# A change to a kernel

A Trainium2 kernel in raw Bass. Each change is traced through the code before it is run; then its result is given, and at the end why.

## The inputs

From the reference program:

~~~python
D_MODEL = 1024
BATCH = 1
SEQ = 512
DEPTH = 2
DEC_BATCH = 1
DEC_SEQ = 32
PAST_LEN = 256
CHUNK = 64
N_A_LAYERS = DEPTH // 2
N_B_LAYERS = DEPTH - N_A_LAYERS
CONV_CH = D_MODEL
CONV_WIDTH = 31
N_HEADS = 16
QK_NOPE = 64
QK_ROPE = 32
V_HEAD = 64
KV_LORA = 256
Q_LORA = 512
ROPE_THETA = 10000.0
QBLOCK = 128
NORM_EPS = 1e-6
ATTN_SCALE = 1.0 / math.sqrt(QK_NOPE + QK_ROPE)
kernel_name = 'yoco_conformer_conv_mla_stream_step'
_drawn_inputs = setup_inputs
def setup_inputs(seed: int = 0) -> dict:
    key = jax.random.key(seed)
    ks = jax.random.split(key, 24)
    f32 = jnp.float32
    nrm = lambda k, shape, fan: jax.random.normal(k, shape, f32) * (fan ** -0.5)
    gain = lambda k, shape: 1.0 + 0.05 * jax.random.normal(k, shape, f32)
    small = lambda k, shape: 0.02 * jax.random.normal(k, shape, f32)
    return {
        'x_prompt': jax.random.normal(ks[0], (BATCH, SEQ, D_MODEL), f32),
        'x_sample': jax.random.normal(ks[1], (DEC_BATCH, DEC_SEQ, D_MODEL), f32),
        'state_conv': jax.random.normal(ks[2], (N_A_LAYERS, DEC_BATCH, CONV_WIDTH - 1, CONV_CH), f32),
        'cache_kv_latent': jax.random.normal(ks[3], (DEC_BATCH, PAST_LEN, KV_LORA), f32),
        'cache_k_rope': jax.random.normal(ks[4], (DEC_BATCH, PAST_LEN, QK_ROPE), f32),
        'g_pre': gain(ks[5], (DEPTH, D_MODEL)),
        'g_post': gain(ks[6], (DEPTH, D_MODEL)),
        'w_a_in': nrm(ks[7], (N_A_LAYERS, D_MODEL, 3 * CONV_CH), D_MODEL),
        'w_a_dw': nrm(ks[8], (N_A_LAYERS, CONV_WIDTH, CONV_CH), CONV_WIDTH),
        'b_a_dw': small(ks[9], (N_A_LAYERS, CONV_CH)),
        'g_a_ln': gain(ks[10], (N_A_LAYERS, CONV_CH)),
        'b_a_ln': small(ks[11], (N_A_LAYERS, CONV_CH)),
        'w_a_out': nrm(ks[12], (N_A_LAYERS, CONV_CH, D_MODEL), CONV_CH),
        'g_kv_in': gain(ks[13], (D_MODEL,)),
        'w_kv_a': nrm(ks[14], (D_MODEL, KV_LORA + QK_ROPE), D_MODEL),
        'g_kv_a': gain(ks[15], (KV_LORA,)),
        'w_kv_b': nrm(ks[16], (KV_LORA, N_HEADS * (QK_NOPE + V_HEAD)), KV_LORA),
        'w_b_in': nrm(ks[17], (N_B_LAYERS, D_MODEL, Q_LORA + N_HEADS * V_HEAD), D_MODEL),
        'g_q_a': gain(ks[18], (N_B_LAYERS, Q_LORA)),
        'w_q_b': nrm(ks[19], (N_B_LAYERS, Q_LORA, N_HEADS * (QK_NOPE + QK_ROPE)), Q_LORA),
        'w_b_out': nrm(ks[20], (N_B_LAYERS, N_HEADS * V_HEAD, D_MODEL), N_HEADS * V_HEAD),
    }
def setup_inputs(seed=0):
    import zlib
    import numpy as np
    out = dict(_drawn_inputs(seed))
    spreads = {}
    factors = {}
    for name, (base, spread) in spreads.items():
        noise = np.random.default_rng([zlib.crc32(name.encode()), seed]).standard_normal(out[name].shape)
        drawn = base * np.exp(spread * noise) if base else spread * noise
        out[name] = __import__('jax').numpy.asarray(drawn.astype(out[name].dtype))
    for name, factor in factors.items():
        out[name] = (out[name] * factor).astype(out[name].dtype)
    return out
~~~

## The kernel

This version passes the check below. Parts that the changes do not touch are left out, as marked.

~~~python
from contextlib import ExitStack
import concourse.bass as bass
from concourse import mybir
F32 = mybir.dt.float32
F32R = mybir.dt.float32r
BF16 = mybir.dt.bfloat16
ALU = mybir.AluOpType
ACT = mybir.ActivationFunctionType
AX_X = mybir.AxisListType.X
P = 128
D = 1024
KD = D // P
SEQ, DEC, PAST = 512, 32, 256
T = SEQ + DEC
HB = T // 2
NB = 2
LORA = 256
KL = LORA // P
QL = 512
KQ = QL // P
HEADS, NOPE, ROPE, VH = 16, 64, 32, 64
# ... lines 22 to 24 left out
SKEYS = KEYS - SEQ
WIDTH = 31
HIST = WIDTH - 1
VCOLS = HIST + SEQ + HIST + DEC
CCOLS = VCOLS - HIST
# ... lines 30 to 32 left out
NEG = -1e30
STAGES = 5
RING = 16
POOL_TAPS = 7
PADDS = POOL_TAPS - 1
LAST_DVE_TAPS, PE_TAPS = 13, 10
# ... lines 39 to 44 stand in the diff
U_Q = U_KV + KD
U_Z = U_Q + KD
U_G = U_Z + 2 * KD
GU = KQ + KL
U_BO = U_G + NG * GU
UNITS = U_BO + 2 * KD
# ... lines 51 to 94 left out
V_BDW = V_DW + 8 * WIDTH
# ... lines 96 to 113 left out
def build(nc, x_t, state_t, ckv_t, ckr_t, w_in, w_ao, w_kv, w_bi, w_qb, w_kb, w_bo, vecs_d, cc_d, ss_d, krs_d,
          y_out, conv_out, c_out, kr_out):
    ctx = ExitStack()
    with ctx:
        def sem(name):
            return ctx.enter_context(nc.semaphore(name))
        def keep(name, shape, dt=F32, side="left"):
            return ctx.enter_context(nc.sbuf_tensor(name, shape, dt, side=side))
        def region(side, *specs):
            st = ExitStack()
            return st, [st.enter_context(nc.sbuf_tensor(n, s, d, side=side)) for n, s, d in specs]
        xT = keep("xT", [P, KD, T])
        zs = keep("zs", [P, KD, T])
# ... lines 127 to 133 left out
        ones = keep("ones", [P, P])
        warm = keep("warm", [1, 1])
        mean_b = keep("mean_b", [P, T])
        rstd_b = keep("rstd_b", [P, T])
        var_b = keep("var_b", [P, T])
        early = keep("early", [1, P], BF16)
        neg = keep("neg", [1, CHUNK], BF16)
        negmax = keep("negmax", [P, 2, 2])
        rowmax = keep("rowmax", [P, 2, 2])
        rowsum = keep("rowsum", [P, 2, 2])
        rinv = keep("rinv", [P, 2, 2])
        sq = keep("sq", [P, 4, HB], F32, "right")
# ... lines 146 to 155 stand in the diff
        c_hi = keep("c_hi", [P, KL, KEYS], F32R, "right")
        c_lo = keep("c_lo", [P, KL, KEYS], F32R, "right")
        right, (qa, cf, kr_ps) = region("right", ("qa", [P, KQ, T], F32), ("cf", [P, KL, KEYS], F32),
                                        ("kr_ps", [2 * ROPE, HB], F32))
        right.close()
        left.close()
        left, (kT, probs, qT, vt, ident) = region(
# ... lines 163 to 165 left out
        right, (pT, rope_a, rope_r) = region(
            "right", ("pT", [P, 2, 512], F32), ("rope_a", [P, 2, HB], F32), ("rope_r", [P, 2, T], F32))
        right.close()
        left.close()
        right, (fsq,) = region("right", ("fsq", [P, NB, 6, HB], F32))
        right.close()
        left, (o_hi, o_lo, btop_hi, btop_lo) = region(
            "left", ("o_hi", [P, KD, T], F32R), ("o_lo", [P, KD, T], F32R),
            ("btop_hi", [P, 8, 512], F32R), ("btop_lo", [P, 8, 512], F32R))
        left.close()
# ... lines 176 to 181 stand in the diff
        stage_in = [sem(f"stage_in{i}") for i in range(STAGES)]
        conv_out_done, rope_moved, krows_in, outs_done = (
            sem("conv_out_done"), sem("rope_moved"), sem("krows_in"), sem("outs_done"))
# ... lines 185 to 191 stand in the diff
        p_evac, psq_done, c_hi_done, qn_hi_done = sem("p_evac"), sem("psq_done"), sem("c_hi_done"), sem("qn_hi_done")
        g_evac_act, exp_done, pt_evac_act = sem("g_evac_act"), sem("exp_done"), sem("pt_evac_act")
        oo_hi, f_evac, fsq_done = sem("oo_hi"), sem("f_evac"), sem("fsq_done")
        const_set, dve_self, var_done, rstd_done = sem("const_set"), sem("dve_self"), sem("var_done"), sem("rstd_done")
        scaled = sem("scaled")
        u_full, u_lo = sem("u_full"), sem("u_lo")
        tap_done, y_ready = sem("tap_done"), sem("y_ready")
        ln_norm, yz_full = sem("ln_norm"), sem("yz_full")
        h_done, xn_full, xn_lo_dve = sem("h_done"), sem("xn_full"), sem("xn_lo_dve")
        xsum_done = sem("xsum_done")
        osum_done, hsum_done, qsum_done, fsum_done = sem("osum_done"), sem("hsum_done"), sem("qsum_done"), sem("fsum_done")
        kr_done, c_full, qn_full = sem("kr_done"), sem("c_full"), sem("qn_full")
        g_evac_dve, rope_done, max_done, prob_done, pt_evac_dve, att_done = (
            sem("g_evac_dve"), sem("rope_done"), sem("max_done"), sem("prob_done"), sem("pt_evac_dve"), sem("att_done"))
        oo_lo, y_done = sem("oo_lo"), sem("y_done")
        pool_self, y_done_pool = sem("pool_self"), sem("y_done_pool")
        pool_set, lo_done, v_done, padd_done = sem("pool_set"), sem("lo_done"), sem("v_done"), sem("padd_done")
        yz_lo, xn_lo, c_lo_done, qn_lo_done = sem("yz_lo"), sem("xn_lo"), sem("c_lo_done"), sem("qn_lo_done")
        xstat_done, mt_done, ystat_done, ymean_done, o_done, ostat_done, hstat_done = (
            sem("xstat_done"), sem("mt_done"), sem("ystat_done"), sem("ymean_done"), sem("o_done"), sem("ostat_done"), sem("hstat_done"))
        ptap_done = sem("ptap_done")
        p_done, pstat_done, g_done = sem("p_done"), sem("pstat_done"), sem("g_done")
        scores_done, pt_done, pv_done, f_done, fstat_done = (
            sem("scores_done"), sem("pt_done"), sem("pv_done"), sem("f_done"), sem("fstat_done"))
        def blk(b):
# ... lines 217 to 222 stand in the diff
            n = unit_cols(u)
            if u >= U_G:
                m = u - U_G
                if m < NG * GU + KD:
                    return rlow_hi[:, m % 8, 0:n], rlow_lo[:, m % 8, 0:n]
                return btop_hi[:, m % 8, 0:n], btop_lo[:, m % 8, 0:n]
            s = u % RING
            if s < 8:
                return rlow_hi[:, s, 0:n], rlow_lo[:, s, 0:n]
            return rtop_hi[:, s - 8, 0:n], rtop_lo[:, s - 8, 0:n]
        def wait_slot(act, u):
            if u < RING:
                return
            if u < U_KV:
                act.wait_ge(mt_done, 3 * (u // 8 - 1))
            elif u < U_Q:
                act.wait_ge(o_done, 12)
            elif u < U_Z:
# ... lines 241 to 263 left out
        def scale_unit(dve, u):
# ... lines 265 to 267 left out
            nc.vector.tensor_scalar(raw, raw, vecs[:, gain:gain + 1], None, ALU.mult).then_inc(scaled, 1)
        def hi(act, u):
            act.wait_ge(stage_in[u % STAGES], 16 * (u // STAGES + 1))
            wait_slot(act, u)
            if unit_gain(u) is not None:
                act.wait_ge(scaled, u - U_KV + 1)
            nc.scalar.activation(slot(u)[0], stage[:, u % STAGES, 0:unit_cols(u)], ACT.Copy).then_inc(hi_done, 1)
        def lo(pool, u):
            pool.wait_ge(hi_done, u + 1)
            h, l = slot(u)
            nc.gpsimd.tensor_tensor(l, stage[:, u % STAGES, 0:unit_cols(u)], h.bitcast(F32),
                                    ALU.subtract).then_inc(lo_done, 1)
        def ready(pe, u):
            pe.wait_ge(lo_done, u + 1)
        def mm3(out, w, xh, xl, start, stop):
            wh, wl = w
            nc.tensor.matmul(out, wh, xh, start=start, stop=False)
            nc.tensor.matmul(out, wh, xl, start=False, stop=False)
            return nc.tensor.matmul(out, wl, xh, start=False, stop=stop)
        def cols(w, c, n=P):
            return w[0][:, c:c + n], w[1][:, c:c + n]
        block = ctx.enter_context(nc.Block())
        @block.sync
        def _(sp):
# ... lines 292 to 304 left out
            sp.dma_start(state[:], state_t).then_inc(state_in, 16)
            for j in range(KD):
                for u in range(8 * (j + 1), 8 * (j + 2)):
                    load(u)
                sp.wait_ge(v_done, j + 1)
                sp.dma_start(conv_out[:, j, 0:HIST], v[:, j % 2, SEQ:SEQ + HIST]).then_inc(conv_out_done, 16)
                sp.dma_start(conv_out[:, j, HIST:2 * HIST], v[:, j % 2, VCOLS - HIST:VCOLS]).then_inc(conv_out_done, 16)
# ... lines 312 to 333 left out
            for g in range(NG):
# ... lines 335 to 340 left out
                if g:
                    first = U_G + GU * (g + 1)
# ... lines 343 to 354 left out
            sp.wait_ge(conv_out_done, 32 * KD)
        @block.scalar
        def _(act):
# ... lines 358 to 365 left out
            def sqrt_of(n, b=None):
                s = slice(0, T) if b is None else blk(b)
                act.wait_ge(var_done, n + 1)
                nc.scalar.activation(var_b[:, s], var_b[:, s], ACT.Sqrt).then_inc(sqrt_done, 1)
            for n in range(4):
                xsquare(n)
            hi(act, 0)
            hi(act, 1)
# ... lines 374 to 376 left out
            hi(act, 2)
            hi(act, 3)
            xsquare(6)
            xsquare(7)
            for n in range(2 * KD):
                b, k = divmod(n, KD)
                act.wait_ge(u_full, n + 1)
                nc.scalar.activation(act_hi[:, k, blk(b)], y[:, k, blk(b)], ACT.Copy).then_inc(uhi_done, 1)
                if n < 4:
                    hi(act, 4 + n)
                if n >= KD:
                    hi(act, n)
                if n == 6:
                    sqrt_of(N_IN + 1, 1)
# ... lines 391 to 397 stand in the diff
                act.wait_ge(v_done, j + 1)
                if i >= PRODS:
                    act.wait_ge(padd_done, PADDS * j + max(1, i - PRODS))
                elif j:
# ... lines 402 to 449 stand in the diff
            def evac_o(n):
                b, m = divmod(n, KD)
                act.wait_ge(o_done, n + 1)
                nc.scalar.activation(y[:, m, blk(b)], ps[:, n % 4, 0:HB], ACT.Square).then_inc(osq_done, 1)
                nc.scalar.activation(zs[:, m, blk(b)], ps[:, n % 4, 0:HB], ACT.Copy).then_inc(o_evac, 1)
            def split_yz(n):
                b, k = divmod(n, KD)
                act.wait_ge(yz_full, n + 1)
                nc.scalar.activation(act_hi[:, k, blk(b)], y[:, k, blk(b)], ACT.Copy).then_inc(yz_hi, 1)
# ... lines 459 to 465 stand in the diff
                nc.scalar.activation(y[:, k, blk(b)], y[:, k, blk(b)], ACT.Silu, bias=vecs[:, V_BLN + k:V_BLN + k + 1],
                                     scale=vecs[:, V_GLN + k:V_GLN + k + 1]).then_inc(ln_silu, 1)
                if n >= 1:
                    split_yz(n - 1)
                if n in AO_AFTER:
                    hi(act, U_AO + KD + AO_AFTER.index(n))
# ... lines 472 to 478 left out
            def xn_split(n):
                b, m = divmod(n, KD)
                act.wait_ge(xn_full, n + 1)
                nc.scalar.activation(act_hi[:, m, blk(b)], zs[:, m, blk(b)], ACT.Copy).then_inc(xn_hi, 1)
            def evac_p(p):
                kind, m, b = TASKS3[p]
                src = ps[:, p % 4, 0:HB]
                act.wait_ge(p_done, p + 1)
                if kind == "z":
                    nc.scalar.activation(zs[:, m, blk(b)], src, ACT.Silu).then_inc(p_evac, 1)
                elif kind == "q":
                    nc.scalar.activation(y[:, KL + m, blk(b)], src, ACT.Square).then_inc(psq_done, 1)
                    nc.scalar.activation(qa[:, m, blk(b)], src, ACT.Copy).then_inc(p_evac, 1)
                elif m < KL:
                    nc.scalar.activation(y[:, m, blk(b)], src, ACT.Square).then_inc(psq_done, 1)
                    nc.scalar.activation(cf[:, m, blk(b)], src, ACT.Copy).then_inc(p_evac, 1)
                else:
                    if b:
                        act.wait_ge(kr_done, 1)
                    nc.scalar.activation(kr_ps[:], ps[0:2 * ROPE, p % 4, 0:HB], ACT.Copy).then_inc(p_evac, 1)
# ... lines 499 to 542 left out
            for k in range(KL):
                nc.scalar.activation(c_hi[:, k, T:KEYS], cf[:, k, T:KEYS], ACT.Copy).then_inc(c_hi_done, 1)
# ... lines 545 to 552 left out
            for p in range(ZTASK, len(TASKS3)):
# ... lines 554 to 560 left out
                if C_AT <= i < C_AT + KL:
                    k = i - C_AT
                    act.wait_ge(c_full, k + 1)
                    nc.scalar.activation(c_hi[:, k, 0:T], cf[:, k, 0:T], ACT.Copy).then_inc(c_hi_done, 1)
                if Q_AT <= i < Q_AT + KQ:
                    k = i - Q_AT
                    act.wait_ge(qn_full, k + 1)
                    nc.scalar.activation(qn_hi[:, k, :], qa[:, k, :], ACT.Copy).then_inc(qn_hi_done, 1)
            def gevac(n):
# ... lines 570 to 573 left out
                bank = task_bank(n)
# ... lines 575 to 602 left out
            def pt_evac(i):
# ... lines 604 to 606 left out
                nc.scalar.activation(pT[:, 0, 0:n], ps[:, 4, 0:n], ACT.Copy).then_inc(pt_evac_act, 1)
# ... lines 608 to 617 left out
            def oo_split(n):
                b, k = divmod(n, KD)
                nc.scalar.activation(o_hi[:, k, blk(b)], zs[:, k, blk(b)], ACT.Copy).then_inc(oo_hi, 1)
            def evac_f(n):
# ... lines 622 to 625 left out
                nc.scalar.activation(fsq[:, b, m if m < 6 else m - 4, :], ps[:, n % 4, 0:HB], ACT.Square).then_inc(fsq_done, 1)
                nc.scalar.activation(zs[:, m, blk(b)], ps[:, n % 4, 0:HB], ACT.Copy,
# ... lines 628 to 631 left out
            for i in range(KD):
                hi(act, U_BO + KD + i)
# ... lines 634 to 637 left out
            sqrt_of(N_F + 1, 1)
        @block.vector
        def _(dve):
            self_count = [0]
            def link(ins):
# ... lines 643 to 648 stand in the diff
            nc.vector.memset(ones[:], 1.0).then_inc(const_set, 1)
            def fold(sums, more, got, count, done, after=0):
                dve.wait_ge(got, count)
                if after:
                    dve.wait_ge(done, after)
                nc.vector.tensor_tensor(sums, sums, more, ALU.add).then_inc(done, 1)
            def variance(n, src, count, b=None):
                s = slice(0, T) if b is None else blk(b)
                dst = var_b[:, s] if b is not None else two(var_b[:])
                nc.vector.tensor_scalar(dst, src, 1.0 / count, EPS, ALU.mult, ALU.add).then_inc(var_done, 1)
            def inverse(n, dst, b=None):
                s = slice(0, T) if b is None else blk(b)
                dve.wait_ge(sqrt_done, n + 1)
                nc.vector.reciprocal(dst[:, s], var_b[:, s]).then_inc(rstd_done, 1)
                dve.wait_ge(rstd_done, n + 1)
            def xfold(b, i):
                if i < 4:
                    fold(y[:, 0:2, blk(b)], y[:, 2 * i:2 * i + 2, blk(b)], xsq_done, 4 * b + i + 1, xsum_done,
# ... lines 667 to 674 left out
            def u_split(n):
                b, k = divmod(n, KD)
                dve.wait_ge(uhi_done, n + 1)
                nc.vector.tensor_tensor(act_lo[:, k, blk(b)], y[:, k, blk(b)], act_hi[:, k, blk(b)].bitcast(F32),
                                        ALU.subtract).then_inc(u_lo, 1)
            dve.wait_ge(vecs_in, 16)
            for n in range(2 * KD):
# ... lines 682 to 688 left out
                if n == 6:
                    dve.wait_ge(xstat_done, 2)
                    variance(N_IN + 1, ps[:, 5, 0:HB], D, 1)
                if n == KD:
                    inverse(N_IN + 1, rstd_b, 1)
                nc.vector.scalar_tensor_tensor(out=y[:, k, blk(b)], in0=xT[:, k, blk(b)],
                                               scalar=vecs[:, V_PRE0 + k:V_PRE0 + k + 1],
                                               in1=rstd_b[:, blk(b)], op0=ALU.mult, op1=ALU.mult).then_inc(u_full, 1)
# ... lines 697 to 709 stand in the diff
                        ins = nc.vector.tensor_scalar(dst, src, tap, vecs[:, V_BDW + j:V_BDW + j + 1], ALU.mult, ALU.add)
                    elif w == 1:
                        ins = nc.vector.tensor_scalar(dst, src, tap, None, ALU.mult)
                    else:
                        dve.wait_ge(tap_done, taps_issued - 1)
                        ins = nc.vector.scalar_tensor_tensor(out=dst, in0=src, scalar=tap, in1=dst,
                                                             op0=ALU.mult, op1=ALU.add)
# ... lines 717 to 731 stand in the diff
                    dve.wait_ge(tap_done, taps_issued)
                    dve.wait_ge(ptap_done, 1)
                    nc.vector.tensor_tensor(y[:, j, 0:SEQ], outs[0], ps[:, 0, 0:SEQ], ALU.add)
                    ins = nc.vector.tensor_tensor(y[:, j, SEQ:T], outs[1], ps[:, 1, 0:DEC], ALU.add)
                ins.then_inc(y_ready, 1)
# ... lines 737 to 748 stand in the diff
            def centre(n):
                b, k = divmod(n, KD)
                return link(nc.vector.tensor_tensor(y[:, k, blk(b)], y[:, k, blk(b)], mean_b[:, blk(b)], ALU.subtract))
            def gate(n):
                b, k = divmod(n, KD)
                dve.wait_ge(ln_silu, n + 1)
                dve.wait_ge(gate_done, k + 1)
                nc.vector.tensor_tensor(y[:, k, blk(b)], y[:, k, blk(b)], zs[:, k, blk(b)], ALU.mult).then_inc(yz_full, 1)
# ... lines 757 to 760 left out
            for n in range(2 * KD):
# ... lines 762 to 766 left out
                nc.vector.tensor_tensor(y[:, k, blk(b)], y[:, k, blk(b)], rstd_b[:, blk(b)], ALU.mult).then_inc(ln_norm, 1)
# ... lines 768 to 771 left out
            def residual(b, gain, evacuated, count, done, between=None):
# ... lines 773 to 778 left out
                for m in range(KD):
                    following = scale(m + 1) if m + 1 < KD else 0
                    dve.wait_ge(dve_self, scaled_at)
                    nc.vector.tensor_tensor(xT[:, m, blk(b)], xT[:, m, blk(b)], zs[:, m, blk(b)], ALU.add).then_inc(done, 1)
# ... lines 783 to 785 left out
            def rotate_keys(b):
# ... lines 787 to 789 left out
                dst = kr[2 * ROPE:3 * ROPE, blk(b)]
# ... lines 791 to 794 left out
                nc.vector.tensor_tensor(dst, dst, tmp, ALU.add).then_inc(kr_done, 1)
# ... lines 796 to 810 left out
            for b in range(NB):
# ... lines 812 to 832 left out
                for m in range(KD):
                    nc.vector.tensor_tensor(zs[:, m, blk(b)], xT[:, m, blk(b)], mean_b[:, blk(b)], ALU.mult).then_inc(xn_full, 1)
# ... lines 835 to 868 left out
            for k in range(KL):
                nc.vector.scalar_tensor_tensor(out=cf[:, k, 0:T], in0=cf[:, k, 0:T], scalar=vecs[:, V_KVA + k:V_KVA + k + 1],
                                               in1=rstd_b[:], op0=ALU.mult, op1=ALU.mult).then_inc(c_full, 1)
# ... lines 872 to 875 left out
            for k in range(KQ):
                nc.vector.scalar_tensor_tensor(out=qa[:, k, :], in0=qa[:, k, :], scalar=vecs[:, V_QA + k:V_QA + k + 1],
                                               in1=rstd_b[:], op0=ALU.mult, op1=ALU.mult).then_inc(qn_full, 1)
            def gevac(n):
# ... lines 880 to 883 left out
                bank = task_bank(n)
                dve.wait_ge(g_done, n + 1)
                if kind == "rope":
                    src = ps[:, bank, 0:HB]
# ... lines 888 to 895 left out
                    nc.vector.tensor_tensor(rope_r[:, g % 2, blk(half)], rope_a[:, 0, :], rope_a[:, 1, :],
                                            ALU.add).then_inc(rope_done, 1)
# ... lines 898 to 909 left out
            def maxima(i):
# ... lines 911 to 918 left out
                nc.vector.tensor_scalar(negmax[:, i % 2, 0:heads], rowmax[:, i % 2, 0:heads], -SCALE, None,
                                        ALU.mult).then_inc(max_done, 1)
# ... lines 921 to 941 left out
            def gated(i):
                g, s = divmod(i, NS)
                dve.wait_ge(pv_done, i + 1)
                if s < 8:
                    m, q = 2 * g + s // 4, P * (s % 4)
                    nc.vector.tensor_tensor(zs[:, m, q:q + P], ps[:, out_bank(i), 0:P], zs[:, m, q:q + P], ALU.mult).then_inc(att_done, 1)
                else:
                    dst = zs[:, 2 * g:2 * g + 2, SEQ:T]
                    nc.vector.tensor_tensor(dst, ps[:, out_bank(i), 0:2 * DEC].rearrange("p (m q) -> p m q", m=2), dst,
                                            ALU.mult).then_inc(att_done, 1)
# ... lines 952 to 969 left out
            for n in range(2 * KD):
                b, k = divmod(n, KD)
                dve.wait_ge(oo_hi, n + 1)
                nc.vector.tensor_tensor(o_lo[:, k, blk(b)], zs[:, k, blk(b)], o_hi[:, k, blk(b)].bitcast(F32),
                                        ALU.subtract).then_inc(oo_lo, 1)
            for b, more, count in ((0, 2, 4), (1, 2, 8), (0, 4, 10), (0, 2, 12)):
                fold(fsq[:, b, 0:2, :], fsq[:, b, more:more + 2, :], fsq_done, count, fsum_done, {10: 1, 12: 3}.get(count, 0))
            for b in range(NB):
                dve.wait_ge(fstat_done, b + 1)
                variance(N_F + b, ps[:, 4 + b, 0:HB], D, b)
                inverse(N_F + b, rstd_b, b)
                dve.wait_ge(f_evac, (12, 16)[b])
                for m in range(POOL_FINAL + 1):
                    if m < POOL_FINAL:
                        at = link(nc.vector.tensor_tensor(zs[:, m, blk(b)], zs[:, m, blk(b)], rstd_b[:, blk(b)], ALU.mult))
                    if m:
                        dve.wait_ge(dve_self, before)
                        nc.vector.tensor_tensor(xT[:, m - 1, blk(b)], xT[:, m - 1, blk(b)], zs[:, m - 1, blk(b)],
                                                ALU.add).then_inc(y_done, 1)
                    before = at
                if b == 0:
# ... lines 991 to 1034 stand in the diff
            for n in range(2 * KD):
                b, k = divmod(n, KD)
                rest(y[:, k, blk(b)], act_hi[:, k, blk(b)], act_lo[:, k, blk(b)], n + 1, yz_lo, yz_hi)
                if n + 1 in AO_AFTER:
                    lo(pool, U_AO + KD + AO_AFTER.index(n + 1))
            def xn_rest(n):
                b, m = divmod(n, KD)
                rest(zs[:, m, blk(b)], act_hi[:, m, blk(b)], act_lo[:, m, blk(b)], n + 1, xn_lo, xn_hi)
            for u in range(U_KV, U_KV + 7):
                lo(pool, u)
            for n in range(0, KD, 2):
                xn_rest(n)
            for u in range(U_KV + 7, U_Z):
                lo(pool, u)
            for n in range(KD, 2 * KD, 2):
                xn_rest(n)
            for k in range(KL):
                rest(cf[:, k, T:KEYS], c_hi[:, k, T:KEYS], c_lo[:, k, T:KEYS], k + 1, c_lo_done, c_hi_done)
# ... lines 1053 to 1073 left out
            for b in range(NB):
                pool.wait_ge(rstd_done, N_F + b + 1)
                pool.wait_ge(f_evac, (12, 16)[b])
                for m in range(POOL_FINAL, KD):
                    nc.gpsimd.tensor_tensor(zs[:, m, blk(b)], zs[:, m, blk(b)], rstd_b[:, blk(b)],
                                            ALU.mult).then_inc(pool_self, 1)
                    if m > POOL_FINAL:
                        pool.wait_ge(pool_self, (KD - POOL_FINAL) * b + m - POOL_FINAL)
                        nc.gpsimd.tensor_tensor(xT[:, m - 1, blk(b)], xT[:, m - 1, blk(b)], zs[:, m - 1, blk(b)],
                                                ALU.add).then_inc(y_done_pool, 1)
                pool.wait_ge(pool_self, (KD - POOL_FINAL) * (b + 1))
                nc.gpsimd.tensor_tensor(xT[:, KD - 1, blk(b)], xT[:, KD - 1, blk(b)], zs[:, KD - 1, blk(b)],
                                        ALU.add).then_inc(y_done_pool, 1)
        @block.tensor
        def _(pe):
            def sums(bank, src, k, done=None):
                ins = nc.tensor.matmul(ps[:, bank, 0:HB], ones[:], src, start=k == 0, stop=k == KD - 1)
                if done is not None:
                    ins.then_inc(done, 1)
            pe.wait_ge(const_set, 1)
            def xstat(b):
# ... lines 1095 to 1108 stand in the diff
                        for k in range(KD):
                            if b == 0:
                                ready(pe, k)
                                if k == 4:
# ... lines 1113 to 1138 stand in the diff
                first, last = i == 0, i == PE_TAPS - 1
                nc.tensor.matmul(ps[:, 0, 0:SEQ], diags[i], v[:, (KD - 1) % 2, w:w + SEQ], start=first, stop=last)
# ... lines 1141 to 1148 stand in the diff
                        ready(pe, units + k)
                    if fresh is not None:
                        fresh(k)
                    last = mm3(ps[:, bank, 0:HB], cols(slot(units + k), P * m), act_hi[:, k, blk(b)],
                               act_lo[:, k, blk(b)], k == 0, k == KD - 1)
                    if stats is not None and k == KD // 2 - 1:
                        stats()
                return last
            def square_sums(bank, src, tiles=2):
                for i in range(tiles):
                    last = nc.tensor.matmul(ps[:, bank, 0:HB], ones[:], src[:, i, :], start=i == 0, stop=i == tiles - 1)
                return last
            def ostat(b):
                pe.wait_ge(osum_done, 3 * (b + 1))
                square_sums(4 + b, y[:, 0:2, blk(b)]).then_inc(ostat_done, 1)
# ... lines 1164 to 1170 stand in the diff
                    last = product(m, U_AO, m, 0, [k])
                    if k == KD - 1:
                        last.then_inc(o_done, 1)
            for n in range(4, 2 * KD):
                b, m = divmod(n, KD)
# ... lines 1176 to 1178 left out
                product(n % 4, U_AO + 8 * (m // 4), m % 4, b, range(KD),
                        {KD: lambda: ostat(0), KD + 4: lambda: hstat(0)}.get(n)).then_inc(o_done, 1)
            def cstat():
                pe.wait_ge(psq_done, 2 * KL + KQ)
                for b in range(NB):
                    last = square_sums(4 + b, y[:, 0:KL, blk(b)], KL)
                last.then_inc(pstat_done, 1)
            def qstat():
                pe.wait_ge(qsum_done, 2)
                for b in range(NB):
                    last = square_sums(6 + b, y[:, KL:KL + 2, blk(b)])
                last.then_inc(pstat_done, 1)
            for p, (kind, m, b) in enumerate(TASKS3):
# ... lines 1192 to 1195 left out
                units, col = {"kv": (U_KV, m), "q": (U_Q, m), "z": (U_Z + 8 * (m // 4), m % 4)}[kind]
# ... lines 1197 to 1211 left out
            def gtask(n):
                g, i = divmod(n, NTASK)
                kind, m, half, _ = GTASKS[i]
                bank = task_bank(n)
# ... lines 1216 to 1249 left out
            def scores(i):
# ... lines 1251 to 1259 left out
                if s < 8:
                    q, n = P * (s % 4), P * (s % 4 + 1)
                    for e in range(2):
                        h = GH * (g % 2) + 2 * (s // 4) + e
                        bank = 2 * (i % 2) + e
# ... lines 1265 to 1363 left out
def kernel(x_prompt, x_sample, state_conv, cache_kv_latent, cache_k_rope,
# ... lines 1365 to 1410 left out
    outs = {"y_out": (P, KD, T), "conv_out": (P, KD, 2 * HIST), "c_out": (P, KL, T), "kr_out": (ROPE, T)}
# ... lines 1412 to 1422 left out
~~~

## The check

Each version is built for the chip and then run in the instruction-level simulator with its race detector on. The run must end, and the outputs must be finite and agree with the reference within bounds. A version can fail by a data race, a semaphore race, a deadlock, NaN or inf, wrong values, a read of memory that it has not written, or a refusal by the build. The simulator fills memory that was never written with NaN and refuses most reads of bytes that still belong to an earlier tile.

## Change 1, to the kernel above

~~~diff
--- before.py
+++ after.py
@@ -39,6 +39,10 @@
 def tap_split(j):
     return (LAST_DVE_TAPS, LAST_DVE_TAPS + PE_TAPS) if j == KD - 1 else (WIDTH - POOL_TAPS, WIDTH - POOL_TAPS)
 PRODS = 4
+GLU_AHEAD = 6
+YMEAN, YSQ = (2, 3), (7, 4)
+def folds(j):
+    return 2 * j
 U_IN = 0
 U_AO = U_IN + 8 * KD
 U_KV = U_AO + 2 * KD
@@ -146,10 +150,10 @@
         left, (act_hi, act_lo, rtop_hi, rtop_lo) = region(
             "left", ("act_hi", [P, KD, T], F32R), ("act_lo", [P, KD, T], F32R),
             ("rtop_hi", [P, 8, 512], F32R), ("rtop_lo", [P, 8, 512], F32R))
-        right, (y, v, sig, a_sb, prod, part, acc, state) = region(
+        right, (y, v, sig, prod, part, ysums, state) = region(
             "right", ("y", [P, KD, T], F32), ("v", [P, 2, VCOLS], F32), ("sig", [P, T], F32),
-            ("a_sb", [P, T], F32), ("prod", [P, PRODS, CCOLS], F32), ("part", [P, 2, CCOLS], F32),
-            ("acc", [P, 2, CCOLS], F32), ("state", [P, KD, HIST], F32))
+            ("prod", [P, PRODS, CCOLS], F32), ("part", [P, 2, CCOLS], F32),
+            ("ysums", [P, 2, T], F32), ("state", [P, KD, HIST], F32))
         right.close()
         qn_hi = keep("qn_hi", [P, KQ, T], F32R, "right")
         qn_lo = keep("qn_lo", [P, KQ, T], F32R, "right")
@@ -176,6 +180,8 @@
         diags = [cc[:, P * i:P * i + P] for i in range(4)] + [kr[:, P * i:P * i + P] for i in range(6)]
         eye = mean_b[:, 0:P]
         ps = ctx.enter_context(nc.psum_tensor("ps", [P, 8, 512], F32))
+        flat = ps[:].rearrange("p b n -> p (b n)")
+        acc = [flat[:, 4 * 512 + CCOLS * i:4 * 512 + CCOLS * i + CCOLS] for i in range(2)]
         x_in = [sem(f"x_in{i}") for i in range(4)]
         vecs_in, tables_in, state_in = sem("vecs_in"), sem("tables_in"), sem("state_in")
         cache_in, c_stored = sem("cache_in"), sem("c_stored")
@@ -185,7 +191,9 @@
         hi_done = sem("hi_done")
         xsq_done, uhi_done = sem("xsq_done"), sem("uhi_done")
         sqrt_done = sem("sqrt_done")
-        mt_evac, prod_done, ysq_done, gate_done = sem("mt_evac"), sem("prod_done"), sem("ysq_done"), sem("gate_done")
+        sig_done, z_evac, prod_done, ysq_done, gate_done = (
+            sem("sig_done"), sem("z_evac"), sem("prod_done"), sem("ysq_done"), sem("gate_done"))
+        state_put, fold_done = sem("state_put"), sem("fold_done")
         diag_done = sem("diag_done")
         ln_silu, yz_hi = sem("ln_silu"), sem("yz_hi")
         o_evac, osq_done, hsq_done, xn_hi = sem("o_evac"), sem("osq_done"), sem("hsq_done"), sem("xn_hi")
@@ -217,6 +225,10 @@
             return slice(b * HB, (b + 1) * HB)
         def pair(b0):
             return ps[:, b0:b0 + 2, 0:HB]
+        def joined(q):
+            return flat[:, 1024 * q + 512 - HB:1024 * q + 512 + HB]
+        def half_of(q, b):
+            return ps[:, 2 * q + b, 512 - HB:512] if b == 0 else ps[:, 2 * q + b, 0:HB]
         def two(ap):
             return ap.rearrange("p (b t) -> p b t", b=NB)
         def slot(u):
@@ -391,7 +403,7 @@
             def ysquare(j):
                 act.wait_ge(y_ready, j + 1)
                 if j >= 2:
-                    act.wait_ge(ystat_done, j - 1)
+                    act.wait_ge(fold_done, folds(max(1, j - 2)))
                 nc.scalar.activation(sq[:, 2 * (j % 2):2 * (j % 2) + 2, :], two(y[:, j, :]), ACT.Square).then_inc(ysq_done, 1)
             def tap_product(j, i):
                 w, after = tap_split(j)[1] + i, i + PRODS
@@ -402,48 +414,56 @@
                     act.wait_ge(padd_done, PADDS * (j - 1) + (after if after < POOL_TAPS else max(1, i)))
                 nc.scalar.activation(prod[:, i % PRODS, :], v[:, j % 2, w:w + CCOLS], ACT.Copy,
                                      scale=vecs[:, V_DW + WIDTH * j + w:V_DW + WIDTH * j + w + 1]).then_inc(prod_done, 1)
-            for j in range(KD):
-                nxt = 8 * (j + 1)
-                act.wait_ge(mt_done, 3 * j + 1)
-                if j >= 1:
-                    act.wait_ge(v_done, j)
-                nc.scalar.activation(two(sig[:]), pair(2 * ((3 * j) % 2)), ACT.Sigmoid).then_inc(mt_evac, 1)
-                def copy_a():
-                    act.wait_ge(mt_done, 3 * j + 2)
-                    nc.scalar.activation(two(a_sb[:]), pair(2 * ((3 * j + 1) % 2)), ACT.Copy).then_inc(mt_evac, 1)
-                if j == 0:
-                    copy_a()
-                else:
-                    for u in range(4):
-                        hi(act, nxt + u)
+            act.wait_ge(state_in, 16)
+            for j in range(KD + 1):
+                nxt, c = 8 * (j + 1), j - 1
+                taps = WIDTH - tap_split(c)[1] if c >= 0 else 0
+                def products(*which):
+                    for i in which:
+                        if i < taps:
+                            tap_product(c, i)
+                def units(*which):
+                    for i in which:
+                        if 0 < j < KD:
+                            hi(act, nxt + i)
+                products(0, 1)
+                if j < KD:
+                    if j >= 2:
+                        act.wait_ge(y_ready, j - 1)
+                    nc.scalar.activation(v[:, j % 2, HIST + SEQ:2 * HIST + SEQ], state[:, j, :], ACT.Copy).then_inc(state_put, 1)
+                units(0, 1)
+                products(2)
+                units(2)
+                products(3)
+                units(3)
+                if j < KD:
+                    act.wait_ge(mt_done, 3 * j + 1)
+                    if j >= 1:
+                        act.wait_ge(v_done, j)
+                    nc.scalar.activation(sig[:], joined((3 * j) % 2), ACT.Sigmoid).then_inc(sig_done, 1)
                 if j >= 2:
                     ysquare(j - 2)
-                if j > 0:
-                    copy_a()
-                if j == 1:
-                    for i in range(4):
-                        hi(act, nxt + 4 + i)
-                for i in range(WIDTH - tap_split(j)[1]):
-                    if i < 4 and 2 <= j < KD - 1:
-                        hi(act, nxt + 4 + i)
-                    tap_product(j, i)
-                    if i == 3:
-                        act.wait_ge(mt_done, 3 * j + 3)
-                        nc.scalar.activation(two(zs[:, j, :]), pair(2 * ((3 * j + 2) % 2)), ACT.Copy).then_inc(mt_evac, 1)
+                units(4)
+                products(4)
+                units(5)
+                products(5)
+                units(6)
+                products(6)
+                units(7)
+                products(7)
                 if j == KD - 3:
                     act.wait_ge(pool_set, 2)
                     for i in range(PE_TAPS):
                         col = V_DW + WIDTH * (KD - 1) + LAST_DVE_TAPS + i
                         nc.scalar.activation(diags[i], eye, ACT.Copy, scale=vecs[:, col:col + 1]).then_inc(diag_done, 1)
-            ysquare(KD - 2)
-            act.wait_ge(mt_evac, 3 * KD)
-            hi(act, U_AO + 4)
+                if j < KD:
+                    act.wait_ge(mt_done, 3 * j + 3)
+                    nc.scalar.activation(zs[:, j, :], joined((3 * j + 2) % 2), ACT.Copy).then_inc(z_evac, 1)
+            act.wait_ge(z_evac, KD)
             for j in range(KD):
                 nc.scalar.activation(zs[:, j, :], zs[:, j, :], ACT.Silu).then_inc(gate_done, 1)
-            for u in range(U_AO + 5, U_AO + 7):
-                hi(act, u)
             load_table(ACT.Sqrt)
-            act.wait_ge(ystat_done, KD - 2)
+            act.wait_ge(fold_done, folds(KD - 3))
             act.wait_ge(y_ready, KD)
             for b in range(NB):
                 nc.scalar.activation(sq[:, 2 + b, :], y[:, KD - 1, blk(b)], ACT.Square).then_inc(ysq_done, 1)
@@ -459,7 +479,6 @@
             for b in range(NB):
                 sqrt_of(N_LN + b, b)
             load_table(ACT.Silu)
-            hi(act, U_AO + 7)
             for n in range(2 * KD):
                 b, k = divmod(n, KD)
                 act.wait_ge(ln_norm, n + 1)
@@ -643,6 +662,7 @@
                 self_count[0] += 1
                 ins.then_inc(dve_self, 1)
                 return self_count[0]
+            nc.vector.memset(v[:, :, 0:HIST], 0.0)
             nc.vector.memset(neg[:], NEG)
             nc.vector.memset(early[:, CHUNK:P], 0.0)
             nc.vector.memset(early[:, 0:CHUNK], 1.0)
@@ -697,13 +717,32 @@
                 if n:
                     u_split(n - 1)
             u_split(2 * KD - 1)
+            def glu(j):
+                a = joined((3 * j + 1) % 2)
+                dve.wait_ge(sig_done, j + 1)
+                dve.wait_ge(mt_done, 3 * j + 2)
+                if j >= 2:
+                    dve.wait_ge(conv_out_done, 32 * (j - 1))
+                    dve.wait_ge(y_ready, j - 1)
+                nc.vector.tensor_tensor(v[:, j % 2, HIST:HIST + SEQ], a[:, 0:SEQ], sig[:, 0:SEQ], ALU.mult)
+                nc.vector.tensor_tensor(v[:, j % 2, 2 * HIST + SEQ:VCOLS], a[:, SEQ:T], sig[:, SEQ:T],
+                                        ALU.mult).then_inc(v_done, 1)
+            def finish(out, a, b):
+                nc.vector.tensor_tensor(out[0], a[:, 0:SEQ], b[:, 0:SEQ], ALU.add)
+                return nc.vector.tensor_tensor(out[1], a[:, SEQ + HIST:CCOLS], b[:, SEQ + HIST:CCOLS], ALU.add)
             taps_issued = 0
+            glu(0)
             for j in range(KD):
+                last = j == KD - 1
+                taps = tap_split(j)[0]
                 dve.wait_ge(v_done, j + 1)
+                dve.wait_ge(state_put, j + 1)
                 if j:
                     dve.wait_ge(y_ready, j)
-                for w in range(tap_split(j)[0]):
-                    dst = acc[:, w % 2, :]
+                for w in range(taps):
+                    if w == taps - GLU_AHEAD and not last:
+                        glu(j + 1)
+                    dst = acc[w % 2]
                     src = v[:, j % 2, w:w + CCOLS]
                     tap = vecs[:, V_DW + WIDTH * j + w:V_DW + WIDTH * j + w + 1]
                     if w == 0:
@@ -717,15 +756,13 @@
                     ins.then_inc(tap_done, 1)
                     taps_issued += 1
                 dve.wait_ge(tap_done, taps_issued)
-                nc.vector.tensor_tensor(acc[:, 0, :], acc[:, 0, :], acc[:, 1, :], ALU.add).then_inc(tap_done, 1)
+                dve.wait_ge(padd_done, PADDS * j + WIDTH - tap_split(j)[1] - 1)
+                rest = part[:, j % 2, :]
+                finish((rest[:, 0:SEQ], rest[:, SEQ + HIST:CCOLS]), acc[1], rest).then_inc(tap_done, 1)
                 taps_issued += 1
                 dve.wait_ge(tap_done, taps_issued)
-                dve.wait_ge(padd_done, PADDS * j + WIDTH - tap_split(j)[1] - 1)
-                last = j == KD - 1
-                outs = (acc[:, 0, 0:SEQ], acc[:, 0, SEQ + HIST:CCOLS]) if last else (y[:, j, 0:SEQ], y[:, j, SEQ:T])
-                nc.vector.tensor_tensor(outs[0], acc[:, 0, 0:SEQ], part[:, j % 2, 0:SEQ], ALU.add)
-                ins = nc.vector.tensor_tensor(outs[1], acc[:, 0, SEQ + HIST:CCOLS], part[:, j % 2, SEQ + HIST:CCOLS],
-                                              ALU.add)
+                outs = (rest[:, 0:SEQ], rest[:, SEQ + HIST:CCOLS]) if last else (y[:, j, 0:SEQ], y[:, j, SEQ:T])
+                ins = finish(outs, acc[0], rest)
                 if last:
                     ins.then_inc(tap_done, 1)
                     taps_issued += 1
@@ -737,12 +774,12 @@
             def moments(b):
                 s = blk(b)
                 dve.wait_ge(ymean_done, b + 1)
-                n = link(nc.vector.tensor_scalar(mean_b[:, s], ps[:, 4 + b, 0:HB], 1.0 / D, None, ALU.mult))
+                n = link(nc.vector.tensor_scalar(mean_b[:, s], ps[:, YMEAN[b], 0:HB], 1.0 / D, None, ALU.mult))
                 dve.wait_ge(dve_self, n)
                 n = link(nc.vector.tensor_tensor(rstd_b[:, s], mean_b[:, s], mean_b[:, s], ALU.mult))
                 dve.wait_ge(dve_self, n)
-                dve.wait_ge(ystat_done, KD + b)
-                n = link(nc.vector.scalar_tensor_tensor(out=var_b[:, s], in0=ps[:, 6 + b, 0:HB], scalar=1.0 / D,
+                dve.wait_ge(ystat_done, b + 1)
+                n = link(nc.vector.scalar_tensor_tensor(out=var_b[:, s], in0=ps[:, YSQ[b], 0:HB], scalar=1.0 / D,
                                                         in1=rstd_b[:, s], op0=ALU.mult, op1=ALU.subtract))
                 dve.wait_ge(dve_self, n)
                 nc.vector.tensor_scalar(var_b[:, s], var_b[:, s], 0.0, EPS, ALU.max, ALU.add).then_inc(var_done, 1)
@@ -991,44 +1028,63 @@
                     fold(fsq[:, 1, 0:2, :], fsq[:, 1, 4:6, :], fsq_done, 14, fsum_done, 2)
         @block.gpsimd
         def _(pool):
-            nc.gpsimd.memset(v[:, :, 0:HIST], 0.0)
             nc.gpsimd.memset(eye, 0.0).then_inc(pool_set, 1)
             pool.wait_ge(pool_set, 1)
             nc.gpsimd.affine_select(out=eye, in_=eye, compare_op=ALU.not_equal, fill=1.0, base=0,
                                     pattern=[[-1, P]], channel_multiplier=1).then_inc(pool_set, 1)
             for u in range(2 * KD):
                 lo(pool, u)
-            pool.wait_ge(state_in, 16)
-            for j in range(KD):
-                nxt = 8 * (j + 1)
-                last = j == KD - 1
-                if 0 < j < KD - 1:
-                    for u in range(4):
-                        lo(pool, nxt + u)
-                if j >= 2:
+            def tap_add(j, i):
+                p = part[:, j % 2, :]
+                if i == 1 and j >= 2:
                     pool.wait_ge(y_ready, j - 1)
-                    pool.wait_ge(conv_out_done, 32 * (j - 1))
-                nc.gpsimd.tensor_copy(v[:, j % 2, HIST + SEQ:2 * HIST + SEQ], state[:, j, :])
-                pool.wait_ge(mt_evac, 3 * j + 2)
-                nc.gpsimd.tensor_tensor(v[:, j % 2, HIST:HIST + SEQ], a_sb[:, 0:SEQ], sig[:, 0:SEQ], ALU.mult)
-                nc.gpsimd.tensor_tensor(v[:, j % 2, 2 * HIST + SEQ:VCOLS], a_sb[:, SEQ:T], sig[:, SEQ:T],
-                                        ALU.mult).then_inc(v_done, 1)
-                if j == 1:
-                    for i in range(4):
-                        lo(pool, nxt + 4 + i)
-                elif j > 1 and not last:
-                    lo(pool, nxt + 4)
-                for i in range(1, WIDTH - tap_split(j)[1]):
-                    if i < 4 and 2 <= j < KD - 1:
-                        lo(pool, nxt + 4 + i)
-                    pool.wait_ge(prod_done, POOL_TAPS * j + i + 1)
-                    p = part[:, j % 2, :]
-                    if i >= 2:
-                        pool.wait_ge(padd_done, PADDS * j + i - 1)
-                    nc.gpsimd.tensor_tensor(p, prod[:, i % PRODS, :], prod[:, 0, :] if i == 1 else p,
-                                            ALU.add).then_inc(padd_done, 1)
-            for u in range(U_AO, U_AO + KD):
-                lo(pool, u)
+                pool.wait_ge(prod_done, POOL_TAPS * j + i + 1)
+                if i >= 2:
+                    pool.wait_ge(padd_done, PADDS * j + i - 1)
+                nc.gpsimd.tensor_tensor(p, prod[:, i % PRODS, :], prod[:, 0, :] if i == 1 else p,
+                                        ALU.add).then_inc(padd_done, 1)
+            def fold(j, squares):
+                n = folds(j)
+                sums = ysums[:, squares, :]
+                new = sq[:, 2 * (j % 2):2 * (j % 2) + 2, :] if squares else y[:, j, :]
+                old = sums if j > 1 else sq[:, 0:2, :] if squares else y[:, 0, :]
+                if squares:
+                    pool.wait_ge(ysq_done, j + 1)
+                    new, sums = new, two(sums)
+                    old = two(old) if j > 1 else old
+                else:
+                    pool.wait_ge(y_ready, j + 1)
+                if n > 2:
+                    pool.wait_ge(fold_done, n - 2)
+                nc.gpsimd.tensor_tensor(sums, new, old, ALU.add).then_inc(fold_done, 1)
+            for j in range(KD + 1):
+                nxt, c = 8 * (j + 1), j - 1
+                adds = WIDTH - tap_split(c)[1] if c >= 0 else 0
+                def units(*which):
+                    for i in which:
+                        if 0 < j < KD:
+                            lo(pool, nxt + i)
+                def add(i):
+                    if i < adds:
+                        tap_add(c, i)
+                units(0)
+                add(1)
+                units(1)
+                add(2)
+                units(2)
+                add(3)
+                units(3, 4)
+                add(4)
+                if j >= 3:
+                    fold(j - 2, 0)
+                units(5)
+                add(5)
+                if j >= 3:
+                    fold(j - 2, 1)
+                units(6)
+                add(6)
+                units(7)
+                add(7)
             def rest(full, half, low, n, done, got):
                 pool.wait_ge(got, n)
                 nc.gpsimd.tensor_tensor(low, full, half.bitcast(F32), ALU.subtract).then_inc(done, 1)
@@ -1095,14 +1151,6 @@
                 pe.wait_ge(xsum_done, 4 * (b + 1))
                 nc.tensor.matmul(ps[:, 4 + b, 0:HB], ones[:], y[:, 0, blk(b)], start=True, stop=True).then_inc(xstat_done, 1)
             xstat(0)
-            def ystats(j):
-                last = j == KD - 1
-                pe.wait_ge(y_ready, j + 1)
-                for b in range(NB):
-                    sums(4 + b, y[:, j, blk(b)], j, ymean_done if last else None)
-                for b in range(NB):
-                    pe.wait_ge(ysq_done, j + 1 + (b if last else 0))
-                    sums(6 + b, sq[:, 2 * (j % 2) + b, :], j, ystat_done if b or last else None)
             for j in range(KD):
                 if j == 0:
                     for b in range(NB):
@@ -1113,26 +1161,28 @@
                                     xstat(1)
                             pe.wait_ge(u_lo, KD * b + k + 1)
                             for t in range(2):
-                                last = mm3(ps[:, 2 * t + b, 0:HB], cols(slot(k), P * t), act_hi[:, k, blk(b)],
+                                last = mm3(half_of(t, b), cols(slot(k), P * t), act_hi[:, k, blk(b)],
                                            act_lo[:, k, blk(b)], k == 0, k == KD - 1)
                                 if b and k == KD - 1:
                                     last.then_inc(mt_done, 1)
                 for i in range(2 if j == 0 else 0, 3):
                     t = 3 * j + i
-                    if t >= 2:
-                        pe.wait_ge(mt_evac, t - 1)
+                    if i == 0:
+                        pe.wait_ge(v_done, j)
+                    elif i == 1:
+                        pe.wait_ge(z_evac, j)
+                    else:
+                        pe.wait_ge(sig_done, j + 1)
                     for k in range(KD):
                         if i == 0:
                             ready(pe, 8 * j + k)
                         w = cols(slot(8 * j + k), P * i)
                         for b in range(NB):
-                            last = mm3(ps[:, 2 * (t % 2) + b, 0:HB], w, act_hi[:, k, blk(b)], act_lo[:, k, blk(b)],
+                            last = mm3(half_of(t % 2, b), w, act_hi[:, k, blk(b)], act_lo[:, k, blk(b)],
                                        k == 0, k == KD - 1)
                     last.then_inc(mt_done, 1)
-                if j >= 2:
-                    ystats(j - 2)
-            pe.wait_ge(mt_evac, 3 * KD - 1)
             pe.wait_ge(v_done, KD)
+            pe.wait_ge(state_put, KD)
             pe.wait_ge(diag_done, PE_TAPS)
             for i in range(PE_TAPS):
                 w = LAST_DVE_TAPS + i
@@ -1141,8 +1191,20 @@
                 ins = nc.tensor.matmul(ps[:, 1, 0:DEC], diags[i], v[:, (KD - 1) % 2, w + SEQ + HIST:w + CCOLS],
                                        start=first, stop=last)
             ins.then_inc(ptap_done, 1)
-            ystats(KD - 2)
-            ystats(KD - 1)
+            def ysum(bank, src, first):
+                return nc.tensor.matmul(ps[:, bank, 0:HB], ones[:], src, start=first, stop=not first)
+            pe.wait_ge(z_evac, KD)
+            pe.wait_ge(fold_done, folds(KD - 2))
+            for b in range(NB):
+                ysum(YMEAN[b], ysums[:, 0, blk(b)], True)
+            ysum(YSQ[0], ysums[:, 1, blk(0)], True)
+            pe.wait_ge(y_ready, KD)
+            for b in range(NB):
+                ysum(YMEAN[b], y[:, KD - 1, blk(b)], False).then_inc(ymean_done, 1)
+            ysum(YSQ[1], ysums[:, 1, blk(1)], True)
+            for b in range(NB):
+                pe.wait_ge(ysq_done, KD + b)
+                ysum(YSQ[b], sq[:, 2 + b, :], False).then_inc(ystat_done, 1)
             def product(bank, units, m, b, kts, stats=None, fresh=None):
                 for k in kts:
                     if m == 0 and b == 0:
@@ -1164,7 +1226,6 @@
             def hstat(b):
                 pe.wait_ge(hsum_done, 3 * (b + 1))
                 square_sums(6 + b, y[:, 0:2, blk(b)]).then_inc(hstat_done, 1)
-            pe.wait_ge(mt_evac, 3 * KD)
             for k in range(KD):
                 pe.wait_ge(yz_lo, k + 1)
                 for m in range(4):
~~~

### Trace

1. Hunks in order.
- Constants: `GLU_AHEAD`, `YMEAN=(2,3)`, `YSQ=(7,4)`, `folds(j)=2j`.
- SBUF: `a_sb` and `acc` leave; `ysums [P,2,T]` enters.
- PSUM: `acc` becomes two 574-column spans from bank 4; `joined`/`half_of` shift the GLU products.
- Semaphores: `mt_evac` leaves; `sig_done`, `z_evac`, `state_put`, `fold_done` enter.
- Scalar: state copy, sigmoid, z copy, `ysquare`, products and units reordered.
- Vector: `v` memset, `glu`, two-step `finish`, `moments` on new banks.
- GpSimd: `tap_add`, `fold`, units.
- PE: new waits, `ysum`, two waits on `mt_evac` removed.

2. Shapes. VCOLS = 30+512+30+32 = 604, CCOLS = 574, HB = 272. `acc[0]` is flat 2048..2622 (banks 4, 5); `acc[1]` is 2622..3196 (banks 5, 6). `half_of(q,0)` is columns 240..512 of bank 2q, and `half_of(q,1)` is 0..272 of bank 2q+1, so `joined(q)` is 544 contiguous columns, all written. Each matmul stays in one bank, and the two groups of a pair have separate banks, so no `start` clears another's bits.

3. Operand rules. The Trainium skill says a Vector instruction may take at most one tensor input from PSUM. The tap accumulate has `in0=src` in SBUF and `in1=dst` in PSUM. `glu` has `a` in PSUM and `sig` in SBUF. Each `finish` takes one `acc` and `rest`, which is SBUF. The last sum takes `outs` (SBUF) and `ps[:, 0]`. All fp32. GpSimd's `fold` and `tap_add` touch only SBUF. Legal throughout.

4. Does each GLU bank get freed before reuse? Task t reuses t-2's banks. i=0 (t=3j) replaces `a` of j-1: `pe.wait_ge(v_done, j)`. i=1 replaces z of j-1: `pe.wait_ge(z_evac, j)`. i=2 replaces sigmoid's input of j: `pe.wait_ge(sig_done, j + 1)`. For j=0 the first two tasks meet unused banks. At j=7, t=21, 22, 23 use banks 2-3, 0-1, 2-3. The tap matmuls into banks 0, 1 follow `v_done` 8; `YMEAN` in 2, 3 follows `z_evac` 8.

5. Could `acc` meet other bank users? `xstat` writes 4 and 5, and Vector reads them before any tap in its own queue. `YSQ[1]` = 4 is written only after `pe.wait_ge(y_ready, KD)`, after the last `acc` read. `YSQ[0]` = 7 lies beyond 3196. No overlap.

6. The `v` slots. `glu(j)` waits `conv_out_done` 32(j-1), `y_ready` j-1 and `sig_done`. For j=2 that is 32 and 1: the DMA of slot 0 and y(0) are finished, and y(0) implies its products through `padd_done`. The state copy writes 542..572 and waits `y_ready` j-1 too; the DMAs read 512..542 and 574..604, disjoint from it. Vector taps wait `state_put` j+1, and PE waits `state_put` 8. Do Scalar's own products see the state copy? They wait `v_done` c+1; `glu(c)` waited `sig_done` c+1, raised by a later Scalar instruction than the state copy. The skill describes ScalarE's queue as strict FIFO, but queue order alone is not taken as a data fence; the path runs through the later instruction's completion increment and back through `v_done`. The Vector memset of columns 0..30 likewise precedes the completion raising `v_done`.

7. Tap counts. `finish` raises `tap_done` once, as the old add did. Tap w waits `taps_issued - 1`, covering w-2. `rest` is overwritten only after `padd_done` 6j+6, or 42+7 = 49 at j=7. Its next GpSimd write, `tap_add(j+2, 1)`, waits `y_ready` j+1. The second `finish` reads `rest` after waiting on the first. The last sum waits on `tap_done` again.

8. Folds. `fold(1,0)` raises `fold_done` to 1, `fold(1,1)` to 2, and `fold(6,1)` to 12 = `folds(6)`, which PE awaits. `ysquare(2)` and `ysquare(3)` wait 2: both slots were consumed by `fold(1,1)`. `ysquare(4)` waits 4. The y(7) squares use slot 1 and wait `folds(5)` = 10. `fold(2,…)` waits 2, covering both earlier sums. For j=1 the shapes are [P,T] for y and [P,2,HB] for squares. `ysq_done` reaches 7, then 8 and 9, as PE waits. `ystat_done` is now 1 and 2, matching `moments`.

9. Deadlock? In Vector's conv j=3, `glu(4)` waits `sig_done` 5. Scalar trip 4 first needs products 0..3 of c=3 (`v_done` 4, done), state copy (`y_ready` 3, done), units 40..43 (`wait_slot` needs `mt_done` 12, through j=3) and `mt_done` 13. Task 12 needs `v_done` 4 and units 32..39, which GpSimd finished in trip 3. None needs conv 3's end. GpSimd trip 4: unit 0, add 1, …, units 3 and 4, add 4, `fold(2)`; Scalar's `ysquare(2)` precedes its unit 4 and needs `y_ready` 3. Product 4 needs one add, product 7 (c=7) three. In trip 8 no units run and adds reach 7, giving 49. No cycle; `glu(0)` needs only the first two tasks and sigmoid.

10. Removed `mt_evac` 3·KD before the output products. These overwrite banks 0..3, where `YMEAN` now sits. Is bank 3 read before product m=3? Scalar runs `sqrt_of(N_LN + b, b)` for both b before the Silu loop; the second awaits `var_done` from `moments(1)`. Silu leads through `gate` and `split_yz` to `yz_lo` 1, on which the product waits. That orders it. Later `ostat` and `hstat` on banks 4..7 come after `moments` by the same path.

11. Memory overlay. Counted in words below `y`, `ysums` lies at about 5196..6284. If KEYS is 800, `cf` takes 5376..6976, and its cache columns lie partly inside `ysums`. A cache load gated only by `y_ready` would race PE's late `ysums` read. KEYS's definition and the load's gate are left out, so this stays unsettled. The prompt columns are written only after `p_done`, later than the sums on PE. Right-side space shrinks.

12. Weighing. No printed line shows a fault. The riskiest new access is the products' write of bank 3 after `YMEAN[1]`, closed by both `sqrt_of` calls before Silu. The remaining risk is a data race on `ysums` behind an unprinted gate. The forecast is a pass.

Verdict before the run: it passes the check (chance of passing: 80 in 100).

### Result

The version passed the check. It also gave the right result on a Trainium2 chip.

## Why change 1 passed

A near version failed with a data race:

~~~text
RaceCondition: Single-core race (core 0)
WRITE(rtop_hi) without proper synchronization with prior op READ(rtop_hi) which is Pool instruction #19, but this WRITE is only synchronized with Pool instructions through #18.
Prior Instruction I-3676 :  PL TensorTensor wait:S[hi_done]>=12 out=[dt.float32r@rtop_lo_set+1536:[[4096, 128], [1, 384]]] in=[dt.float32@stage_set+512:[[2560, 128], [1, 384]], dt.float32@rtop_hi_set+1536:[[4096, 128], [1, 384]]] op=AluOpType.subtract  update:S[lo_done]++1
[cut]
~~~

From that version to this one:

~~~diff
--- before.py
+++ after.py
@@ -425,5 +425,5 @@
                 def units(*which):
                     for i in which:
-                        if j < KD:
+                        if 0 < j < KD:
                             hi(act, nxt + i)
                 products(0, 1)
@@ -1063,5 +1063,5 @@
                 def units(*which):
                     for i in which:
-                        if j < KD:
+                        if 0 < j < KD:
                             lo(pool, nxt + i)
                 def add(i):
~~~

Each weight unit must be split exactly once. Units 0 to 15 are issued before the GLU loop: Scalar's earlier loop holds `if n >= KD: hi(act, n)`, and GpSimd runs `for u in range(2 * KD): lo(pool, u)`. In trip 0, `nxt` is 8, so `if 0 < j < KD` is what keeps units 8 to 15 from being issued again. Trips 1 to 7 then cover 16 to 71, which is through `U_AO + 7`; that is why the separate `U_AO` splits could be removed.

The near version used `j < KD`. The message's prior read, `wait:S[hi_done]>=12`, with `rtop_hi` offset 1536 = 3·512 and `stage` offset 512, is `lo(11)`: slot 11 − 8 = 3, stage 11 % 5 = 1. The message does not name the writer; it is likely the second `hi(11)`. Nothing orders it: `wait_slot` returns at once for `u < RING`, `stage_in` was already met, and it stands before trip 0's `mt_done` wait. That the write is synchronized only through Pool #18 fits `lo(10)`, likely through the stage reload that `hi(15)` waited on; that gate is not printed.

The deciding rule comes from the code: each unit may be issued once only, and a unit below `RING` has no release wait on its slot.

The trace in hindsight. Steps 4, 8 and 10 carried the pass: GLU bank release, fold counts and the reuse of bank 3. The guard in `units` for trip 0 was never examined; step 9 noted only that "In trip 8 no units run".

The 12 folds and 49 adds recount. Step 11 rested on left-out lines (KEYS, the cache load's gate); the passing run settles that doubt for the checker.

To carry over. When a change moves the issue of weight units into a loop with a different trip range, list the units issued before and inside the loop, first trip included, and check that each is split once, especially where the slot wait returns early.
